# A change to a kernel

A Trainium2 kernel in raw Bass. Each change is traced through the code before it is run; then its result is given, and at the end why.

## The inputs

From the reference program:

~~~python
D_MODEL = 1024
BATCH = 1
SEQ = 256
DEPTH = 2
N_META = 16
EPS = 1e-6
GATE_CLAMP = 1.0 - 1e-6
CONV_DIM = D_MODEL // 2
CONV_K = 31
MLA_HEADS = D_MODEL // 128
Q_RANK = D_MODEL // 4
KV_RANK = D_MODEL // 8
NOPE_DIM = 64
ROPE_DIM = 32
V_DIM = 64
QK_DIM = NOPE_DIM + ROPE_DIM
ROPE_BASE = 10000.0
Q_BLOCK = 128
HGRN_HEADS = D_MODEL // 256
HGRN_DK = 128
HGRN_DV = (D_MODEL // 2) // HGRN_HEADS
HGRN_CHUNK = 64
D_FF = 4 * D_MODEL
N_BRANCH = 3
SPLIT_SIZES = (
    2 * CONV_DIM,
    Q_RANK,
    KV_RANK,
    ROPE_DIM,
    HGRN_HEADS * HGRN_DK,
    HGRN_HEADS * HGRN_DK,
    HGRN_HEADS * HGRN_DV,
    HGRN_HEADS * HGRN_DV,
    N_BRANCH * D_MODEL,
)
SPLIT_POINTS = tuple(int(s) for s in np.cumsum(SPLIT_SIZES)[:-1])
N_IN = int(sum(SPLIT_SIZES))
DEEPNORM_ALPHA = (2.0 * DEPTH) ** 0.25
DEEPNORM_BETA = (8.0 * DEPTH) ** -0.25
LN_EPS = 1e-5
N_ATTN_HEADS = 8
REL_BUCKETS = 32
REL_MAX_DIST = 2048
A_HEADS = 8
A_HEAD_DIM = D_MODEL // 16
A_BLOCK = 128
def setup_inputs(seed=0):
    out = dict(first_inputs(seed))
    for name, value in second_inputs(seed + 1).items():
        if name != "x":
            out[name + "_2"] = value
    return out
def setup_inputs(seed=0):
    import zlib
    import numpy as np
    out = dict(_drawn_inputs(seed))
    spreads = {}
    factors = {'conv_ln_b': 4.386,
     'q_a_norm_g': 3.512,
     'q_norm_g': 3.492,
     'k_norm_g': 3.84,
     'rel_bias_2': 4.632,
     'ab_conv_2': 2.825,
     'ab_head_norm_2': 34.105,
     'c_gate_b_2': 8.0,
     'c_cmp_pos_2': 4.663,
     'moe_br_g_2': 7.07,
     'moe_br_e_2': 26.068}
    for name, (base, spread) in spreads.items():
        noise = np.random.default_rng([zlib.crc32(name.encode()), seed]).standard_normal(out[name].shape)
        drawn = base * np.exp(spread * noise) if base else spread * noise
        out[name] = jnp.asarray(drawn.astype(out[name].dtype))
    for name, factor in factors.items():
        out[name] = (out[name] * factor).astype(out[name].dtype)
    return out
~~~

## The kernel

This version passes the check below. Parts that the changes do not touch are left out, as marked.

~~~python
from contextlib import ExitStack
import numpy as np
import concourse.bass as bass
from concourse import mybir
F32 = mybir.dt.float32
ALU = mybir.AluOpType
ACT = mybir.ActivationFunctionType
AX = mybir.AxisListType
D = 1024
KT = D // 128
DEPTH = 2
N_META = 16
SEQ = 256
T = SEQ + N_META
TOK1 = [(0, 128), (128, 128), (256, T - 256)]
TP = 288
# ... lines 17 to 19 left out
HEADS = 8
NOPE, ROPE, QK, VD = 64, 32, 96, 64
H4 = 4
SB, SS = 32, 4
NB = TP // SB
D_FF = 4 * D
FT = D_FF // 128
ALPHA = (2.0 * DEPTH) ** 0.25
# ... lines 28 to 30 left out
NEXP, EH = 16, D // 2
NEG = -1e30
A_SCALE, C_SCALE = 64 ** -0.5, 128 ** -0.5
CHUNK = 1024
RING = 12
def feature_chunks(w):
    k, m = w.shape
    return w.reshape(k // 128, 128, m // 128, 128).transpose(2, 1, 0, 3).reshape(m // 128, 128, k)
def grouped(w, n):
    t = feature_chunks(w)
    return t.reshape(t.shape[0] // n, n, 128, -1).transpose(0, 2, 1, 3).reshape(-1, 128, n * t.shape[2])
def token_chunks(w):
    return w.reshape(4, 2, 128, 512).transpose(0, 2, 1, 3).reshape(4, 128, 1024)
# ... lines 44 to 47 left out
def weight_stream(i):
    out = []
    for l in range(DEPTH):
        w = i["w_in"][l]
        at = np.cumsum([0, 1024, 256, 128, 32, 512, 512, 512, 512, 3072])
        conv, cq, ckv, rope, hq, hf, hi, hg, gate = (w[:, at[j] : at[j + 1]] for j in range(9))
# ... lines 54 to 60 left out
        gates = [feature_chunks(gate[:, g * D : (g + 1) * D]) for g in range(3)]
        out += [gates[0], grouped(i["w_conv_out"][l], 2), gates[2]]
        uq = i["w_uq"][l].reshape(2, 128, HEADS, QK).transpose(2, 1, 0, 3)
# ... lines 64 to 77 stand in the diff
    w = i["c_w_in_2"][0]
    kv = w[:, D : D + 1536].reshape(D, 3, 2, 256)
# ... lines 80 to 86 left out
    return np.concatenate(out, axis=0)
def experts(gate, up, down):
# ... lines 89 to 96 stand in the diff
        out[name] = (at, n)
        at += n
    return out, at
PARAMS, NPAR = layout(
# ... lines 101 to 106 left out
CONSTS, NCONST = layout([
# ... lines 108 to 173 left out
        self.eng, self.step, self.count, self.loop = eng, step, {}, None
    def __call__(self, ins, sem=None):
        sem = sem or self.step
# ... lines 177 to 181 left out
    def enter(self, i, per):
        self.loop, self.before = (i, per), dict(self.count)
    def leave(self, times):
        for name, n in self.loop[1].items():
            assert self.count.get(name, 0) - self.before.get(name, 0) == n, (name, self.count[name], self.before.get(name, 0))
            self.count[name] += n * (times - 1)
        self.loop = None
class Banks:
    def __init__(self, psum, full, free):
        self.psum, self.full, self.free = psum, full, free
        self.next, self.uses, self.of = 0, [0] * 8, {}
        self.loop = None
# ... lines 194 to 197 left out
        self.next, self.uses[b] = (b + 1) % 8, n + 1
        assert key not in self.of, key
# ... lines 200 to 205 left out
    def await_(self, eng, key, loop=None):
# ... lines 207 to 211 left out
    def await_read(self, eng, key, loop=None):
        b, n = self.of[key]
        eng.wait_ge(self.free[b], n + 1 if loop is None else n + 1 + loop)
def build_program(nc, stream, params, consts, x_in, out, scratch):
    n_chunks = stream.shape[0] // 128
    with ExitStack() as ctx:
        def sb(name, *shape):
            return ctx.enter_context(nc.sbuf_tensor(name, [128, *shape], F32))
        sems = {}
        def sem(name):
            if name not in sems:
                sems[name] = ctx.enter_context(nc.semaphore(name))
            return sems[name]
        ring = sb("ring", RING, CHUNK)
        XT = sb("XT", KT, T)
        HN = sb("HN", KT, T)
        SQ = sb("SQ", 8 * TP)
        PAR = sb("PAR", NPAR)
        CST = sb("CST", NCONST)
# ... lines 231 to 242 stand in the diff
            used[0] += n
            assert used[0] <= region.shape[1], (used[0], region.shape)
            if len(shape) == 2:
                return v.rearrange("p (a b) -> p a b", a=shape[0])
            if len(shape) == 3:
                return v.rearrange("p (a b c) -> p a b c", a=shape[0], b=shape[1])
            return v
        HC = at_region(4, T + CONV_K - 1)
        CO = at_region(4, T)
        HB = at_region(4, TP)
        HK = at_region(4, TP)
# ... lines 254 to 263 stand in the diff
        HD = [at_region(1024 + 4 * 256) for _ in range(2)]
        HA = [at_region(TP + 96) for _ in range(2)]
        HAT = at_region(3, 4, TP)
        first = used[0]
# ... lines 268 to 273 left out
        first = max(first, used[0])
        used[0] = work
        F1 = at_region(FT, T)
        OT = CO
        HO = HB
        used[0] = 0
        YT = MIX[:, :, :256]
# ... lines 281 to 285 left out
        BIN = at_region(8, 259)
# ... lines 287 to 308 stand in the diff
        def par(name, rows=128):
            at, n = PARAMS[name]
            return PAR[:rows, at : at + n]
# ... lines 312 to 317 left out
        HT = XT[:, :, N_META:T]
        banks = Banks(psum, [sem(f"bank_full{b}") for b in range(8)], [sem(f"bank_free{b}") for b in range(8)])
# ... lines 320 to 324 left out
        def _(pe):
# ... lines 326 to 337 left out
            def chunk():
# ... lines 339 to 342 left out
                value = 16 * (n // RING + 1)
                pe.wait_ge(arrived[n % RING], value if state["loop"] is None else value + 16 * state["loop"])
# ... lines 345 to 356 stand in the diff
                for c in range(4):
                    w = chunk()
                    for i, (lo, n) in enumerate(tiles):
                        for k in range(2):
# ... lines 361 to 376 stand in the diff
            def start():
# ... lines 378 to 395 stand in the diff
                    for j in range(4):
                        project((name, l, j), hn)
                tokens(("hi", l), lambda k, lo, n: HN[:, k, lo : lo + n], TOK1)
            def mla_in(l):
# ... lines 400 to 403 left out
            def conv_norm(l):
                pe.wait_ge(sem("conv_out"), l + 1)
                column_sums(("conv_mean", l), lambda k: CO[:, k, :], 4, T)
                pe.wait_ge(sem("conv_squares"), l + 1)
# ... lines 408 to 421 stand in the diff
                qq = d[:, 0:1024].rearrange("p (j h t) -> p j h t", j=8, h=4)
# ... lines 423 to 488 left out
            def att_values(l, p):
                dst, done = take("pv", l, p)
                for h in (2 * p, 2 * p + 1):
                    banks.await_read(pe, ("att_turned", l, h))
                    row = dst[64 * (h % 2) : 64 * (h % 2) + 64, :]
                    for s, (lo, k) in enumerate(TOK1):
                        b = (0, T, T + T - 128)[s]
# ... lines 496 to 527 stand in the diff
                    for k in range(KT):
                        mm(dst[:4, :256], PAR[:, at + 8 * k + 4 * g : at + 8 * k + 4 * g + 4], ht(k), k == 0, k == 7, done if k == 7 else None)
            def gate_rows():
                pe.wait_ge(sem("gate_rows"), 1)
# ... lines 532 to 573 left out
            def b_norm():
# ... lines 575 to 580 left out
                for g in range(2):
# ... lines 582 to 602 stand in the diff
# ... lines 603 to 607 left out
            def expert_gates(l):
                pe.wait_ge(sem("expert_gates"), 2 * l + 2)
# ... lines 610 to 613 left out
# ... lines 614 to 634 stand in the diff
                    project(("c_k", j), ht, 256)
# ... lines 636 to 702 left out
        def bc(ap, shape):
            return ap.to_broadcast(shape)
        SCALE_MLA = QK ** -0.5
        @block.scalar
        def _(act):
            lane = Lane(act, sem("scalar_step"))
            loop = {"v": None}
            def fn(dst, src, f, sem_=None, **kw):
                lane(nc.scalar.activation(dst, src, f, **kw), sem_)
# ... lines 712 to 714 left out
            def wait_bank(*key):
                return banks.await_(act, key, loop["v"])
            def evacuate(key, dst, n=T, f=ACT.Copy, rows=128, **kw):
                fn_free(dst, wait_bank(*key)[:rows, :n], f, key, **kw)
            def root(ap):
                fn(ap, ap, ACT.Sqrt, sem("root"))
# ... lines 721 to 741 stand in the diff
                for j in range(4):
                    evacuate(("conv_g", l, j), MIX[:, j, :], f=ACT.Sigmoid)
            def hgrn_in(l):
# ... lines 745 to 752 left out
            def mla_in(l):
                for j in range(2):
                    src = wait_bank("cq", l, j)
                    fn(SQ[:, T * (4 + j) : T * (5 + j)], src[:, :T], ACT.Square, sem("latent_squares") if j else None)
                    fn_free(CQ[:, j, :], src[:, :T], ACT.Copy, ("cq", l, j))
                src = wait_bank("ckv", l)
                fn(SQ[:, T * 6 : T * 7], src[:, :T], ACT.Square, sem("latent_squares"))
# ... lines 760 to 772 stand in the diff
                banks.await_read(act, ("conv_var", l))
# ... lines 774 to 780 stand in the diff
                fn(HB[:, :, :T], HB[:, :, :T], ACT.Ln, sem("logs"), scale=-1.0, bias=1.0)
                act.wait_ge(sem("strip_args"), l + 1)
                fn(HKK[:, :, :], HKK[:, :, :], ACT.Exp, sem("strip_exps"))
# ... lines 784 to 787 left out
            def hgrn_turn(l, i):
# ... lines 789 to 832 left out
            def ff1(l):
                for m in range(FT):
                    evacuate(("ff1", l, m), F1[:, m, :], f=ACT.Relu)
            def ab_in():
                for j in range(4):
                    evacuate(("aq", j), AQ[:, j, :], 256, scale=A_SCALE)
                for j in range(4):
# ... lines 840 to 852 stand in the diff
                fn(ROWS[:4, 5, :], ROWS[:4, 5, :], ACT.Ln, sem("forget_logs"), bias=1.0)
            def gate_rows():
# ... lines 855 to 857 left out
            def b_conv():
# ... lines 859 to 886 left out
            def b_norm():
                act.wait_ge(sem("b_centered"), 1)
                fn(SQ[:, :1024], YAB[:, 4:8, :].rearrange("p h t -> p (h t)"), ACT.Square, sem("b_squares"))
# ... lines 890 to 902 stand in the diff
                for i in range(2):
                    act.wait_ge(sem("group_max"), l + 1)
                    s = RT[:, 56 + 4 * i : 60 + 4 * i]
                    fn(s, RT[:, 20 * i : 20 * i + 4], ACT.Exp, sem("group_exps"), bias=RT[:, 42 + i : 43 + i], accum_out=RT[:, 44 + i : 45 + i])
                act.wait_ge(sem("top_gap"), l + 1)
                fn(RT[:, 46:48], RT[:, 46:48], ACT.Exp, sem("top_exps"))
            def expert_gates(l):
# ... lines 910 to 922 stand in the diff
# ... lines 923 to 962 left out
        def _(dve):
# ... lines 964 to 966 left out
            def tt(dst, a, b, op, done=None):
                lane(nc.vector.tensor_tensor(dst, a, b, op), done)
            def ts(dst, a, s1, s2, op0, op1=None, done=None):
                ins = nc.vector.tensor_scalar(dst, a, s1, s2, op0) if op1 is None else nc.vector.tensor_scalar(dst, a, s1, s2, op0, op1)
                lane(ins, done)
            def stt(dst, a, s, b, op0, op1, done=None):
                lane(nc.vector.scalar_tensor_tensor(dst, a, s, b, op0, op1), done)
            def ttr(dst, a, b, op0, op1, init, acc, done=None):
                lane(nc.vector.tensor_tensor_reduce(dst, a, b, 1.0, init, op0, op1, acc), done)
            def wait_bank(*key):
                return banks.await_(dve, key, loop["v"])
            def free(ins, *key):
                ins.then_inc(banks.freed(key), 1)
                banks.await_read(dve, key, loop["v"])
# ... lines 981 to 1009 left out
            def bias():
                for g in range(4):
                    src = wait_bank("bias", g)[:, :].rearrange("p (h c) -> p h c", h=2)
                    mask = bc(cst("causal", 128, 256)[:, None, :], [128, 2, 256])
                    count = bc(cst("logcount")[:, None, :], [128, 2, 256])
                    tt(BIAS_C[:, 2 * g : 2 * g + 2, :], src, mask, ALU.add)
                    free(nc.vector.tensor_tensor(BIAS_A[:, 2 * g : 2 * g + 2, :], src, count, ALU.add), "bias", g)
            def norm(r):
                mean_eps(("norm", r), RS[:, :T], T, D, EPS)
# ... lines 1019 to 1025 stand in the diff
                    banks.await_read(dve, ("conv_g", l, j))
                    free(nc.vector.tensor_tensor(HC[:, j, CONV_K - 1 :], src[:, :T], MIX[:, j, :], ALU.mult), "conv_a", l, j)
            def conv_taps(l):
                w, b = par(f"convw{l}"), par(f"convb{l}")
                for j in range(4):
                    for i in range(CONV_K):
# ... lines 1032 to 1034 left out
                        else:
                            stt(CO[:, j, :], x, wi, CO[:, j, :], ALU.mult, ALU.add, sem("conv_out") if (i, j) == (CONV_K - 1, 3) else None)
            def conv_norm(l):
                mean_eps(("conv_mean", l), MU[:, :T], T, 512, 0.0)
                tt(CO[:, :, :], CO[:, :, :], bc(MU[:, None, :T], [128, 4, T]), ALU.subtract, sem("conv_centered"))
# ... lines 1040 to 1053 stand in the diff
                    ts(HK[:, j, :T], HK[:, j, :T], ST[:, 4 * l + j : 4 * l + j + 1], None, ALU.mult)
                ts(HB[:, :, :T], HK[:, :, :T], CLAMP, None, ALU.min, done=sem("clamped"))
# ... lines 1056 to 1087 left out
            def hgrn_norm(l):
                for h in range(4):
                    mean_eps(("hgrn_var", l, h), HR[:, h, :], T, 128, EPS)
# ... lines 1091 to 1097 stand in the diff
                for k in range(2):
                    stt(CQ[:, k, :], CQ[:, k, :], par(f"qa{l}")[:, k : k + 1], RS[:, :T], ALU.mult, ALU.mult, sem("latents") if k else None)
# ... lines 1100 to 1102 left out
            def head_norm(l, which):
# ... lines 1104 to 1138 left out
                    free(nc.vector.tensor_tensor(XT[:, m, :], src[:, :T], XT[:, m, :], ALU.add), "mix_out", l, m)
# ... lines 1140 to 1142 left out
                    free(nc.vector.tensor_tensor(XT[:, m, :], src[:, :T], XT[:, m, :], ALU.add), "ff2", l, m)
# ... lines 1144 to 1154 left out
                ts(ROWS[:4, 1:3, :], ROWS[:4, 1:3, :], -1.0, None, ALU.mult, done=sem("gate_rows"))
# ... lines 1156 to 1214 left out
            def b_norm():
# ... lines 1216 to 1218 left out
                tt(y, y, AQ[:, 0:4, :], ALU.subtract, sem("b_centered"))
                for g in range(2):
                    mean_eps(("b_var", g), AQ[:, 2 * g : 2 * g + 2, :].rearrange("p h t -> p (h t)"), 512, 128, LN_EPS)
# ... lines 1222 to 1239 stand in the diff
                tt(scratch_, scratch_, bc(cst("rank")[:, None, :], s4), ALU.mult)
                lane(nc.vector.tensor_reduce(RT[:, 48:50], scratch_, AX.X, ALU.max))
                tt(dst, scratch_, bc(RT[:, 48:50, None], s4), ALU.is_equal)
            def router(l):
# ... lines 1244 to 1247 left out
                    free(nc.vector.tensor_copy(RT[:, 20 * i : 20 * i + 20], src[:, :20]), "router", l, i)
# ... lines 1249 to 1274 left out
                for i in range(2):
# ... lines 1276 to 1300 stand in the diff
                if s:
                    wait_bank("c_hidden", 0)
                pos = par("pos")
                for g in range(2):
                    x = BIN[:, 2 * s + g, :256].rearrange("p (c r) -> p r c", r=16)
                    for a in range(2):
                        pv = pos[:, 32 * s + 16 * a : 32 * s + 16 * a + 16, None]
# ... lines 1308 to 1374 left out
                    lane(nc.gpsimd.tensor_tensor(F1[:, m, :], F1[:, m, :], F1[:, m, :], ALU.mult), sem("squared"))
# ... lines 1376 to 1383 left out
        def _(sp):
# ... lines 1385 to 1396 left out
            for n in range(RING * rounds, n_chunks):
                sp.wait_ge(w_used, n - RING + 1)
                load(n, n % RING)
            for k in range(KT):
                sp.wait_ge(sem("ln_done"), KT * 3 + k + 1)
# ... lines 1402 to 1431 stand in the diff
        s += [("b_turn", h), ("b_values", h)]
    s += [("b_norm",)]
    for l in range(2):
        if l:
            s += [("c_in",), ("blocks", 0), ("compress", 0), ("blocks", 1), ("compress", 1), ("compress2",), ("c_scores", 0)]
# ... lines 1437 to 1443 stand in the diff
    from concourse.bass_utils import run_bass_kernel_spmd
# ... lines 1445 to 1455 left out
    scratch = nc.dram_tensor("bias_by_distance", (HEADS, 384), F32, kind="Internal").ap()
# ... lines 1457 to 1460 left out
~~~

## The check

Each version is built for the chip and then run in the instruction-level simulator with its race detector on. The run must end, and the outputs must be finite and agree with the reference within bounds. A version can fail by a data race, a semaphore race, a deadlock, NaN or inf, wrong values, a read of memory that it has not written, or a refusal by the build. The simulator fills memory that was never written with NaN and refuses most reads of bytes that still belong to an earlier tile.

## Change 1, to the kernel above

~~~diff
--- before.py
+++ after.py
@@ -64,14 +64,14 @@
         out += [padded(uq.reshape(2, 4, 128, 2 * QK).transpose(0, 2, 1, 3).reshape(2, 128, 8 * QK))]
         ukv = i["w_ukv"][l].reshape(128, HEADS, 2, 64).transpose(0, 2, 1, 3)
         out += [ukv.reshape(1, 128, 1024)]
-        out += [grouped(i["w_hgrn_out"][l], 2), gates[1], grouped(i["w_attn_out"][l], 2)]
+        out += [gates[1], grouped(i["w_hgrn_out"][l], 2), grouped(i["w_attn_out"][l], 2)]
         out += [feature_chunks(i["w_out"][l]), feature_chunks(i["w_ff1"][l])]
         f2 = feature_chunks(i["w_ff2"][l])
         out += [f2.reshape(KT, 128, 4, 1024).transpose(0, 2, 1, 3).reshape(-1, 128, 1024)]
     w = i["ab_w_in_2"][0]
     part = lambda j: w[:, 512 * j : 512 * j + 512]
     out += [feature_chunks(part(0)), feature_chunks(part(1)), token_chunks(part(2))]
-    out += [feature_chunks(part(3)), feature_chunks(part(4)), token_chunks(part(5)), feature_chunks(part(6))]
+    out += [feature_chunks(part(3)), feature_chunks(part(4)), feature_chunks(part(6)), token_chunks(part(5))]
     out += [feature_chunks(i["ab_w_out_2"][0])]
     moe = lambda l: experts(i["moe_w_gate_2"][l], i["moe_w_up_2"][l], i["moe_w_down_2"][l])
     out += [moe(0)]
@@ -89,8 +89,10 @@
     out = []
     for e in range(NEXP):
         g, u = feature_chunks(gate[e]), feature_chunks(up[e])
-        out += [np.stack([g, u], 1).reshape(8, 128, 1024), grouped(down[e], 2)]
-    return np.concatenate(out, axis=0)
+        out += [np.stack([g, u], 1).reshape(8, 128, 1024)]
+        if e:
+            out += [grouped(down[e - 1], 2)]
+    return np.concatenate([*out, grouped(down[-1], 2)], axis=0)
 def layout(widths):
     at, out = 0, {}
     for name, n in widths:
@@ -231,12 +233,12 @@
         BIAS_C = sb("BIAS_C", HEADS, 256)
         BIAS_A = sb("BIAS_A", HEADS, 256)
         MIX = sb("MIX", KT, T)
-        GATE = sb("GATE", KT, T)
+        GATES = [sb(f"GATE{b}", KT, T) for b in range(2)]
         RS = sb("RS", TP)
         MU = sb("MU", TP)
         psum = ctx.enter_context(nc.psum_tensor("psum", [128, 8, 512], F32))
         used = [0]
-        region = sb("region", (212000 - 4 * (RING * CHUNK + 4 * KT * T + 8 * TP + NPAR + NCONST + 16 * 256 + 2 * TP + 240 + 120 + 64)) // 4)
+        region = sb("region", (212000 - 4 * (RING * CHUNK + 5 * KT * T + 8 * TP + NPAR + NCONST + 16 * 256 + 2 * TP + 240 + 120 + 64)) // 4)
         def at_region(*shape):
             n = int(np.prod(shape))
             v = region[:, used[0] : used[0] + n]
@@ -254,10 +256,10 @@
         HQ = at_region(4, TP)
         HG = at_region(4, T)
         HV = at_region(3, 512)
-        HR = HV[:, :, :].rearrange("p a b -> p (a b)")[:, : 4 * T].rearrange("p (h t) -> p h t", h=4)
+        HR = HK[:, :, :T]
         CQ = at_region(2, T)
         CKV = at_region(T)
-        MV = at_region(3, 512)
+        MV = HV
         KR = at_region(T)
         work = used[0]
         HKK = at_region(4, TP)
@@ -287,22 +289,22 @@
         BC = at_region(8, 256)
         SBO = at_region(4, 256)
         YAB = at_region(KT, 256)
-        ROWS = at_region(8, 256)
+        ROWS = SQ[:, :2048].rearrange("p (r t) -> p r t", r=8)
         COLS = at_region(16)
-        P = [at_region(2, 256) for _ in range(4)]
+        P = [GATES[1][:, :, :].rearrange("p k t -> p (k t)")[:, 512 * j : 512 * j + 512].rearrange("p (i t) -> p i t", i=2) for j in range(4)]
         PT = [at_region(384) for _ in range(4)]
         PC = [at_region(2, 16) for _ in range(2)]
         PCT = [at_region(256) for _ in range(2)]
         KC = at_region(30)
         VC = at_region(2, 128)
         CG = at_region(2, 24)
-        BLK = ROWS[:, 0:4, :].rearrange("p a b -> p (a b)")[:, :960].rearrange("p (i n) -> p i n", i=32)
+        BLK = at_region(960).rearrange("p (i n) -> p i n", i=32)
         CHID = BC
         used[0] = mixer
         GB = at_region(NEXP, 256)
         GATT = at_region(256)
         SGM = at_region(4, 256)
-        HE = at_region(4, 256)
+        HE = [at_region(4, 256) for _ in range(2)]
         SM = sb("SM", 240)
         RT = sb("RT", 120)
         ST = sb("ST", 64)
@@ -345,12 +347,14 @@
                 return ring[:, n % RING, :]
             def take(*key):
                 return banks.take(pe, key), banks.filled(key)
-            def project(key, x, n=T, chunks=1):
+            def project(key, x, n=T, chunks=1, ready=None):
                 dst, done = take(*key)
                 for c in range(chunks):
                     w = chunk()
                     for k in range(KT):
                         last = c == chunks - 1 and k == KT - 1
+                        if ready is not None:
+                            ready(8 * c + k)
                         mm(dst[:, :n], w[:, 128 * k : 128 * k + 128], x(8 * c + k), c + k == 0, last, done if last else None)
             def tokens(key, x, tiles):
                 dsts = [take(*key, i) for i in range(len(tiles))]
@@ -361,16 +365,20 @@
                             last = c == 3 and k == 1
                             mm(dsts[i][0][:n, :], x(2 * c + k, lo, n), w[:, 512 * k : 512 * k + 512],
                                c + k == 0, last, dsts[i][1] if last else None)
-            def half_projects(key, x, n):
-                for c in range(4):
+            def half_projects(key, x, n, parts=range(4), ready=None):
+                for c in parts:
                     w = chunk()
                     for j in range(2):
                         dst, done = take(*key, 2 * c + j)
                         for k in range(4):
+                            if ready is not None and (c, j) == (parts[0], 0):
+                                ready(k)
                             mm(dst[:, :n], w[:, 512 * j + 128 * k : 512 * j + 128 * k + 128], x(k), k == 0, k == 3, done if k == 3 else None)
-            def column_sums(key, x, kt, n):
+            def column_sums(key, x, kt, n, ready=None):
                 dst, done = take(*key)
                 for k in range(kt):
+                    if ready is not None:
+                        ready(k)
                     mm(dst[:, :n], ones(128, 128), x(k), k == 0, k == kt - 1, done if k == kt - 1 else None)
             sq = lambda k, n=T: SQ[:, n * k : n * k + n]
             hn = lambda k: HN[:, k, :]
@@ -378,18 +386,18 @@
                 pe.wait_ge(sem("loaded"), 48)
                 dst, done = take("bucket_bias")
                 mm(dst[:HEADS, :384], PAR[:BUCKETS, PARAMS["rel"][0] : PARAMS["rel"][0] + HEADS], cst("bucket", rows=BUCKETS), done=done)
+            def till(name, before):
+                return lambda k: pe.wait_ge(sem(name), before + k + 1)
             def bias():
                 pe.wait_ge(sem("hankel"), 16)
                 for g in range(4):
                     dst, done = take("bias", g)
                     mm(dst[:, :], cst("flip"), SQ[:, 512 * g : 512 * g + 512], done=done)
             def norm(r):
-                pe.wait_ge(sem("norm_squares"), r + 1)
-                column_sums(("norm", r), sq, KT, T)
+                column_sums(("norm", r), sq, KT, T, till("norm_squares", KT * r))
             def conv_in(l):
-                pe.wait_ge(sem("normed"), 2 * l + 1)
-                for j in range(4):
-                    project(("conv_a", l, j), hn)
+                for j in range(4):
+                    project(("conv_a", l, j), hn, ready=None if j else till("normed", KT * 2 * l))
                     project(("conv_g", l, j), hn)
             def hgrn_in(l):
                 for name in ("hf", "hq", "hg"):
@@ -408,14 +416,10 @@
                 column_sums(("conv_var", l), sq, 4, T)
             def gate(l, b, m):
                 project(("gate", l, b, m), hn)
-            def branch_out(l, b):
-                src, ready = ((CO, "conv_done"), (HO, "hgrn_done"), (OT, None))[b]
-                if ready:
-                    pe.wait_ge(sem(ready), l + 1)
-                else:
-                    for p in range(4):
-                        banks.await_read(pe, ("pv", l, p))
-                half_projects(("branch", l, b), lambda k: src[:, k, :T], T)
+            def branch_out(l, b, c):
+                src, name = ((CO, "conv_done"), (HO, "hgrn_done"), (OT, None))[b]
+                ready = till(name, 4 * l) if name else lambda k: banks.await_read(pe, ("pv", l, k))
+                half_projects(("branch", l, b), lambda k: src[:, k, :T], T, (c,), None if c else ready)
             def hgrn_block(l, i):
                 pe.wait_ge(sem("decayed"), NB * l + i + 1)
                 d = HD[i % 2]
@@ -496,32 +500,29 @@
                         mm(row[:, lo:T], MV[:k, s, 64 * h : 64 * h + 64], PT2[h % 2][:k, b : b + T - lo], s == 0, s == 2,
                            done if (h % 2, s) == (1, 2) else None)
             def mix_out(l):
-                pe.wait_ge(sem("mixed"), KT * (l + 1))
                 for m in range(KT):
-                    project(("mix_out", l, m), lambda k: MIX[:, k, :])
+                    project(("mix_out", l, m), lambda k: MIX[:, k, :], ready=None if m else till("mixed", KT * l))
             def ff1(l):
-                pe.wait_ge(sem("normed"), 2 * l + 2)
                 for m in range(FT):
-                    project(("ff1", l, m), hn)
+                    project(("ff1", l, m), hn, ready=None if m else till("normed", KT * (2 * l + 1)))
             def ff2(l):
-                pe.wait_ge(sem("squared"), FT * (l + 1))
                 for m in range(KT):
-                    project(("ff2", l, m), lambda k: F1[:, k, :], chunks=4)
+                    project(("ff2", l, m), lambda k: F1[:, k, :], chunks=4, ready=None if m else till("squared", FT * l))
             ht = lambda k: HT[:, k, :]
             ht_tok = lambda k, lo, n: HT[:, k, lo : lo + n]
             TOK2 = [(0, 128), (128, 128)]
             def ab_in():
-                banks.await_read(pe, ("ff2", DEPTH - 1, KT - 1))
                 for name in ("aq", "ak"):
                     for j in range(4):
-                        project((name, j), ht, 256)
+                        project((name, j), ht, 256, ready=lambda k: banks.await_read(pe, ("ff2", DEPTH - 1, k)) if (name, j) == ("aq", 0) else None)
                 tokens(("av",), ht_tok, TOK2)
-            def ab_in2():
-                for j in range(8):
-                    project(("bqk", j), ht, 256)
+            def bqk_in(j):
+                project(("bqk", j), ht, 256)
+            def bo_in(j):
+                project(("bo", j), ht, 256)
+            def bv_in():
                 tokens(("bv",), ht_tok, TOK2)
-                for j in range(4):
-                    project(("bo", j), ht, 256)
+            def if_in():
                 at = PARAMS["wif"][0]
                 for g in range(2):
                     dst, done = take("if", g)
@@ -582,21 +583,19 @@
                     dst, done = take("b_var", g)
                     mm(dst[:, :], ones(128, 128), SQ[:, 512 * g : 512 * g + 512], done=done)
             def y_out(l):
-                if l == 0:
-                    pe.wait_ge(sem("y_ready"), 1)
-                    banks.await_read(pe, ("a_pv", 3))
-                else:
-                    banks.await_read(pe, ("c_pv", HEADS - 1))
+                def ready(k):
+                    if l:
+                        banks.await_read(pe, ("c_pv", k))
+                    elif k < 4:
+                        banks.await_read(pe, ("a_pv", k))
+                    else:
+                        pe.wait_ge(sem("y_ready"), k - 3)
                 for m in range(KT):
-                    project(("y_out", l, m), lambda k: YAB[:, k, :], 256)
+                    project(("y_out", l, m), lambda k: YAB[:, k, :], 256, ready=None if m else ready)
             def layer_norm(r):
-                if r % 2:
-                    pe.wait_ge(sem("moe_done"), r // 2 + 1)
-                else:
-                    banks.await_read(pe, ("y_out", r // 2, KT - 1))
-                column_sums(("ln_mean", r), ht, KT, 256)
-                pe.wait_ge(sem("ln_squares"), r + 1)
-                column_sums(("ln_var", r), lambda k: sq(k, 256), KT, 256)
+                ready = till("moe_done", KT * (r // 2)) if r % 2 else lambda k: banks.await_read(pe, ("y_out", r // 2, k))
+                column_sums(("ln_mean", r), ht, KT, 256, ready)
+                column_sums(("ln_var", r), lambda k: sq(k, 256), KT, 256, till("ln_squares", KT * r))
             def router(l):
                 pe.wait_ge(sem("ln_done"), KT * (2 * l + 1))
                 at = PARAMS[f"router{l}"][0]
@@ -614,21 +613,31 @@
                 for e in range(NEXP):
                     dst, done = take("gate_row", l, e)
                     mm(dst[:, :256], ident(16)[:, e : e + 1].to_broadcast([16, 128]), GATT[:16, :], done=done)
+            def gate_up(key):
+                for j in range(4):
+                    project((*key, "gate", j), ht, 256)
+                    project((*key, "up", j), ht, 256)
+            def down(key, buffer, count):
+                half_projects((*key, "down"), lambda k: HE[buffer][:, k, :], 256, ready=lambda k: pe.wait_ge(sem("hidden"), count + k + 1))
+            def moe_first(l):
+                pe.wait_ge(sem("ln_done"), KT * (2 * l + 1))
+                gate_up(("moe", l, 0))
             def moe(l):
-                with pe.Fori(0, NEXP) as e:
-                    state["loop"], banks.loop = e, 2 * e
-                    for j in range(4):
-                        project(("moe_gate", l, j), ht, 256)
-                        project(("moe_up", l, j), ht, 256)
-                    pe.wait_ge(sem("hidden"), (4 * NEXP + 4) * l + 8 + 4 * e)
-                    half_projects(("moe_down", l), lambda k: HE[:, k, :], 256)
+                first = (4 * NEXP + 8) * l + 8
+                with pe.Fori(0, NEXP // 2 - 1) as i:
+                    state["loop"], banks.loop = 2 * i, 4 * i
+                    for j in range(2):
+                        gate_up(("moe", l, 1 + j))
+                        down(("moe", l, j), j, first + 4 * j + 8 * i)
                 state["loop"] = banks.loop = None
-                state["n"] += RING * (NEXP - 1)
-                banks.uses = [n + 2 * (NEXP - 1) for n in banks.uses]
+                state["n"] += RING * 2 * (NEXP // 2 - 2)
+                banks.uses = [n + 4 * (NEXP // 2 - 2) for n in banks.uses]
+                gate_up(("moe", l, NEXP - 1))
+                for e in (NEXP - 2, NEXP - 1):
+                    down(("moe", l, e), e % 2, first + 4 * e)
             def c_in():
-                pe.wait_ge(sem("ln_done"), KT * 2)
-                for j in range(4):
-                    project(("c_src", j), ht, 256)
+                for j in range(4):
+                    project(("c_src", j), ht, 256, ready=None if j else till("ln_done", KT))
                 for j in range(8):
                     project(("c_q", j), ht, 256)
                 for j in range(4):
@@ -721,21 +730,23 @@
             def start():
                 act.wait_ge(sem("lower_bound_args"), 1)
                 fn(ST[:, 8:16], ST[:, 8:16], ACT.Exp, sem("lower_bound_exps"))
-            def bias():
+            def hankel():
+                wait_bank("norm", 2 * DEPTH - 1)
+                hankel_ = bass.AP(scratch.tensor, 0, [[1, 128], [384, HEADS], [1, 256]])
+                act.dma_start(SQ[:, : 8 * 256].rearrange("p (h c) -> p h c", h=8), hankel_).then_inc(sem("hankel"), 16)
+            def store_bias():
                 banks.await_read(act, ("bucket_bias",))
                 act.dma_start(scratch, MIX[:HEADS, 0:2, :].rearrange("p a b -> p (a b)")[:, :384]).then_inc(sem("bias_stored"), 16)
                 act.wait_ge(sem("bias_stored"), 16)
-                hankel = bass.AP(scratch.tensor, 0, [[1, 128], [384, HEADS], [1, 256]])
-                act.dma_start(SQ[:, : 8 * 256].rearrange("p (h c) -> p h c", h=8), hankel).then_inc(sem("hankel"), 16)
             def norm(r):
                 if r == 0:
                     act.wait_ge(sem("loaded"), 48)
-                    wait_bank("bias", 3)
-                elif r % 2:
-                    banks.await_read(act, ("mix_out", r // 2, KT - 1))
-                else:
-                    banks.await_read(act, ("ff2", r // 2 - 1, KT - 1))
-                fn(SQ[:, : KT * T], XT[:, :, :].rearrange("p k t -> p (k t)"), ACT.Square, sem("norm_squares"))
+                for k in range(KT):
+                    if r % 2:
+                        banks.await_read(act, ("mix_out", r // 2, k))
+                    elif r:
+                        banks.await_read(act, ("ff2", r // 2 - 1, k))
+                    fn(SQ[:, T * k : T * k + T], XT[:, k, :], ACT.Square, sem("norm_squares"))
                 banks.await_read(act, ("norm", r))
                 root(RS[:, :T])
             def conv_in(l):
@@ -760,13 +771,11 @@
                 fn_free(CKV[:, :], src[:, :T], ACT.Copy, ("ckv", l))
                 fn_free(KR[NOPE:QK, :], wait_bank("rope", l)[NOPE:QK, :T], ACT.Copy, ("rope", l))
             def gate(l, b, m):
-                if b == 0 and l:
-                    act.wait_ge(sem("mixed"), KT * (l - 1) + m + 1)
-                elif b == 1:
+                if b == 2:
                     banks.await_read(act, ("branch", l, 0, m))
-                elif b == 2:
-                    act.wait_ge(sem("gated"), KT * l + m + 1)
-                evacuate(("gate", l, b, m), GATE[:, m, :], f=ACT.Sigmoid)
+                elif l:
+                    act.wait_ge(sem(("mixed", "gated")[b]), KT * (l - 1) + m + 1)
+                evacuate(("gate", l, b, m), GATES[b % 2][:, m, :], f=ACT.Sigmoid)
             def conv_norm(l):
                 act.wait_ge(sem("conv_centered"), l + 1)
                 fn(SQ[:, : 4 * T], CO[:, :, :].rearrange("p k t -> p (k t)"), ACT.Square, sem("conv_squares"))
@@ -774,7 +783,7 @@
                 root(RS[:, :T])
                 act.wait_ge(sem("conv_scaled"), l + 1)
                 for j in range(4):
-                    fn(CO[:, j, :], CO[:, j, :], ACT.Silu, sem("conv_done") if j == 3 else None,
+                    fn(CO[:, j, :], CO[:, j, :], ACT.Silu, sem("conv_done"),
                        scale=par(f"clng{l}")[:, j : j + 1], bias=par(f"clnb{l}")[:, j : j + 1])
             def hgrn_prep(l):
                 act.wait_ge(sem("clamped"), l + 1)
@@ -840,13 +849,13 @@
                     evacuate(("ak", j), AK[:, j, :], 256)
                 for i in range(2):
                     evacuate(("av", i), AV[:, i, :], 512)
-            def ab_in2():
-                for j in range(8):
-                    evacuate(("bqk", j), BIN[:, j, 3:259], 256)
+            def bqk_in(j):
+                evacuate(("bqk", j), BIN[:, j, 3:259], 256)
+            def bv_in():
                 for i in range(2):
                     evacuate(("bv", i), BV[:, i, :], 512)
-                for j in range(4):
-                    evacuate(("bo", j), SBO[:, j, :], 256, ACT.Sigmoid)
+            def bo_in(j):
+                evacuate(("bo", j), SBO[:, j, :], 256, ACT.Sigmoid)
             def b_gates():
                 act.wait_ge(sem("forget_abs"), 1)
                 fn(ROWS[:4, 5, :], ROWS[:4, 5, :], ACT.Exp, scale=-1.0)
@@ -890,13 +899,14 @@
                 banks.await_read(act, ("b_var", 1))
                 root(AQ[:, 0:4, :])
             def layer_norm(r):
-                act.wait_ge(sem("ln_centered"), r + 1)
-                fn(SQ[:, :2048].rearrange("p (k t) -> p k t", k=KT), HT, ACT.Square, sem("ln_squares"))
+                for k in range(KT):
+                    act.wait_ge(sem("ln_centered"), KT * r + k + 1)
+                    fn(SQ[:, 256 * k : 256 * k + 256], HT[:, k, :], ACT.Square, sem("ln_squares"))
                 banks.await_read(act, ("ln_var", r))
                 root(RS[:, :256])
-                act.wait_ge(sem("ln_scaled"), r + 1)
                 l, j = r // 2, r % 2
                 for k in range(KT):
+                    act.wait_ge(sem("ln_scaled"), KT * r + k + 1)
                     fn(HT[:, k, :], HT[:, k, :], ACT.Identity, sem("ln_done"),
                        scale=par(f"lng{j}_{l}")[:, k : k + 1], bias=par(f"lnb{j}_{l}")[:, k : k + 1])
             def router(l):
@@ -910,13 +920,20 @@
                 evacuate(("gates_turned", l), GATT[:16, :], 256, rows=16)
                 for e in range(NEXP):
                     evacuate(("gate_row", l, e), GB[:, e, :], 256)
+            def silu_gates(key, j, loop_):
+                for t in range(4):
+                    act.wait_ge(sem("hidden"), j + t + 1 if loop_ is None else j + t + 1 + loop_)
+                    evacuate((*key, "gate", t), SGM[:, t, :], 256, ACT.Silu)
+            def moe_first(l):
+                silu_gates(("moe", l, 0), (4 * NEXP + 8) * l + 4, None)
             def moe(l):
-                with act.Fori(0, NEXP) as e:
-                    loop["v"] = 2 * e
-                    for j in range(4):
-                        act.wait_ge(sem("hidden"), (4 * NEXP + 4) * l + j + 1 + 4 * e)
-                        evacuate(("moe_gate", l, j), SGM[:, j, :], 256, ACT.Silu)
+                first = (4 * NEXP + 8) * l + 8
+                with act.Fori(0, NEXP // 2 - 1) as i:
+                    loop["v"] = 4 * i
+                    for j in range(2):
+                        silu_gates(("moe", l, 1 + j), first + 4 * j, 8 * i)
                 loop["v"] = None
+                silu_gates(("moe", l, NEXP - 1), first + 4 * (NEXP - 2), None)
             def c_in():
                 for j in range(4):
                     evacuate(("c_src", j), BIN[:, j, :256], 256)
@@ -1019,7 +1036,7 @@
                 reciprocal_root(RS[:, :T])
                 g = par(f"norm{1 + r % 2}{r // 2}")
                 for k in range(KT):
-                    stt(HN[:, k, :], XT[:, k, :], g[:, k : k + 1], RS[:, :T], ALU.mult, ALU.mult, sem("normed") if k == KT - 1 else None)
+                    stt(HN[:, k, :], XT[:, k, :], g[:, k : k + 1], RS[:, :T], ALU.mult, ALU.mult, sem("normed"))
             def conv_in(l):
                 for j in range(4):
                     src = wait_bank("conv_a", l, j)
@@ -1040,14 +1057,14 @@
                 mean_eps(("conv_var", l), RS[:, :T], T, 512, EPS)
                 reciprocal_root(RS[:, :T])
                 tt(CO[:, :, :], CO[:, :, :], bc(RS[:, None, :T], [128, 4, T]), ALU.mult, sem("conv_scaled"))
-            def branch_out(l, b):
-                for m in range(KT):
+            def branch_out(l, b, c):
+                gate_ = GATES[b % 2]
+                for m in (2 * c, 2 * c + 1):
                     src = wait_bank("branch", l, b, m)
                     banks.await_read(dve, ("gate", l, b, m))
-                    dst = GATE if b else MIX
-                    free(nc.vector.tensor_tensor(dst[:, m, :], src[:, :T], GATE[:, m, :], ALU.mult), "branch", l, b, m)
+                    free(nc.vector.tensor_tensor((gate_ if b else MIX)[:, m, :], src[:, :T], gate_[:, m, :], ALU.mult), "branch", l, b, m)
                     if b:
-                        tt(MIX[:, m, :], MIX[:, m, :], GATE[:, m, :], ALU.add, sem(("gated", "mixed")[b - 1]))
+                        tt(MIX[:, m, :], MIX[:, m, :], gate_[:, m, :], ALU.add, sem(("gated", "mixed")[b - 1]))
             def hgrn_prep(l):
                 for j in range(4):
                     banks.await_read(dve, ("hf", l, j))
@@ -1091,7 +1108,7 @@
                 reciprocal_root(HR)
                 tt(HO[:, :, :T], HO[:, :, :T], HR, ALU.mult)
                 for h in range(4):
-                    stt(HO[:, h, :T], HO[:, h, :T], par(f"hn{l}")[:, h : h + 1], HG[:, h, :], ALU.mult, ALU.mult, sem("hgrn_done") if h == 3 else None)
+                    stt(HO[:, h, :T], HO[:, h, :T], par(f"hn{l}")[:, h : h + 1], HG[:, h, :], ALU.mult, ALU.mult, sem("hgrn_done"))
             def mla_norm(l):
                 mean_eps(("cq_var", l), RS[:, :T], T, 256, EPS)
                 reciprocal_root(RS[:, :T])
@@ -1222,18 +1239,19 @@
                 reciprocal_root(AQ[:, 0:4, :])
                 tt(y, y, AQ[:, 0:4, :], ALU.mult)
                 for h in range(4):
-                    stt(YAB[:, 4 + h, :], YAB[:, 4 + h, :], par("abhead")[:, h : h + 1], SBO[:, h, :], ALU.mult, ALU.mult, sem("y_ready") if h == 3 else None)
+                    stt(YAB[:, 4 + h, :], YAB[:, 4 + h, :], par("abhead")[:, h : h + 1], SBO[:, h, :], ALU.mult, ALU.mult, sem("y_ready"))
             def y_out(l):
                 for m in range(KT):
                     src = wait_bank("y_out", l, m)
                     free(nc.vector.scalar_tensor_tensor(HT[:, m, :], HT[:, m, :], ALPHA, src[:, :256], ALU.mult, ALU.add), "y_out", l, m)
             def layer_norm(r):
-                shape = [128, KT, 256]
                 mean_eps(("ln_mean", r), MU[:, :256], 256, D, 0.0)
-                tt(HT, HT, bc(MU[:, None, :256], shape), ALU.subtract, sem("ln_centered"))
+                for k in range(KT):
+                    tt(HT[:, k, :], HT[:, k, :], MU[:, :256], ALU.subtract, sem("ln_centered"))
                 mean_eps(("ln_var", r), RS[:, :256], 256, D, LN_EPS)
                 reciprocal_root(RS[:, :256])
-                tt(HT, HT, bc(RS[:, None, :256], shape), ALU.mult, sem("ln_scaled"))
+                for k in range(KT):
+                    tt(HT[:, k, :], HT[:, k, :], RS[:, :256], ALU.mult, sem("ln_scaled"))
             def first_of(dst, x, top, scratch_):
                 s4 = [128, 2, 4]
                 tt(scratch_, x, bc(top, s4), ALU.is_equal)
@@ -1276,25 +1294,44 @@
                     e = SM[:, 200 + 16 * i : 216 + 16 * i].rearrange("p (g j) -> p g j", g=4)
                     tt(e, bc(RT[:, 64 + 4 * i : 68 + 4 * i, None], [128, 4, 4]), bc(RT[:, None, 104 + 4 * i : 108 + 4 * i], [128, 4, 4]),
                        ALU.mult, sem("expert_gates"))
+            def hidden(key, buffer, gate_):
+                for j in range(4):
+                    src = wait_bank(*key, "up", j)
+                    free(nc.vector.tensor_tensor(HE[buffer][:, j, :], src[:, :256], gate_, ALU.mult), *key, "up", j)
+                    banks.await_read(dve, (*key, "gate", j), loop["v"])
+                    tt(HE[buffer][:, j, :], HE[buffer][:, j, :], SGM[:, j, :], ALU.mult, sem("hidden"))
+            def add_output(key):
+                for m in range(KT):
+                    src = wait_bank(*key, "down", m)
+                    free(nc.vector.tensor_tensor(YT[:, m, :], src[:, :256], YT[:, m, :], ALU.add), *key, "down", m)
+            def moe_start(l):
+                for j in range(8):
+                    ts(YT[:, j, :], HT[:, j, :], ALPHA, None, ALU.mult, done=sem("hidden"))
+            def moe_first(l):
+                for j in range(4):
+                    src = wait_bank("moe", l, 0, "up", j)
+                    banks.await_read(dve, ("moe", l, 0, "gate", j))
+                    free(nc.vector.tensor_tensor(HE[0][:, j, :], src[:, :256], SGM[:, j, :], ALU.mult), "moe", l, 0, "up", j)
+            def moe_hidden(l):
+                banks.await_read(dve, ("gate_row", l, 0))
+                for j in range(4):
+                    tt(HE[0][:, j, :], HE[0][:, j, :], GB[:, 0, :], ALU.mult, sem("hidden"))
+                banks.await_read(dve, ("gate_row", l, NEXP - 1))
             def moe(l):
-                banks.await_read(dve, ("gate_row", l, NEXP - 1))
-                for j in range(4):
-                    ts(YT[:, 2 * j : 2 * j + 2, :], HT[:, 2 * j : 2 * j + 2, :], ALPHA, None, ALU.mult, done=sem("hidden"))
                 gates = GB[:, :, :].rearrange("p e t -> p (e t)")
-                with dve.Fori(0, NEXP) as e:
-                    loop["v"] = 2 * e
-                    lane.enter(e, {"hidden": 4})
-                    for j in range(4):
-                        src = wait_bank("moe_up", l, j)
-                        free(nc.vector.tensor_tensor(HE[:, j, :], src[:, :256], gates[:, bass.ds(256 * e, 256)], ALU.mult), "moe_up", l, j)
-                        banks.await_read(dve, ("moe_gate", l, j), loop["v"])
-                        tt(HE[:, j, :], HE[:, j, :], SGM[:, j, :], ALU.mult, sem("hidden"))
-                    for m in range(KT):
-                        src = wait_bank("moe_down", l, m)
-                        free(nc.vector.tensor_tensor(YT[:, m, :], src[:, :256], YT[:, m, :], ALU.add), "moe_down", l, m)
-                    lane.leave(NEXP)
+                with dve.Fori(0, NEXP // 2 - 1) as i:
+                    loop["v"] = 4 * i
+                    lane.enter(i, {"hidden": 8})
+                    for j in range(2):
+                        hidden(("moe", l, 1 + j), (1 + j) % 2, gates[:, bass.ds(512 * i + 256 * (1 + j), 256)])
+                        add_output(("moe", l, j))
+                    lane.leave(NEXP // 2 - 1)
                 loop["v"] = None
-                lane(nc.vector.tensor_copy(HT, YT[:, :, :]), sem("moe_done"))
+                hidden(("moe", l, NEXP - 1), 1, GB[:, NEXP - 1, :])
+                for e in (NEXP - 2, NEXP - 1):
+                    add_output(("moe", l, e))
+                for k in range(KT):
+                    lane(nc.vector.tensor_copy(HT[:, k, :], YT[:, k, :]), sem("moe_done"))
             def blocks(s):
                 for g in range(2):
                     banks.await_read(dve, ("c_src", 2 * s + g))
@@ -1402,30 +1439,36 @@
                 sp.dma_start(out[:, k, :], HT[:, k, :]).then_inc(sem("stored"), 16)
             sp.wait_ge(sem("stored"), 16 * KT)
 def schedule():
-    s = [("start",), ("bias",)]
+    s = [("start",), ("norm", 0), ("store_bias",)]
     for l in range(DEPTH):
-        s += [("norm", 2 * l), ("conv_in", l), ("hgrn_in", l), ("mla_in", l), ("hgrn_prep", l), ("conv_taps", l)]
-        s += [("gate", l, 0, m) for m in range(KT)]
-        s += [("conv_norm", l), ("branch_out", l, 0), ("mla_norm", l)]
+        s += [("norm", 2 * l)] if l else []
+        s += [("conv_in", l), ("conv_taps", l), ("hgrn_in", l), ("mla_in", l), ("conv_norm", l), ("mla_norm", l), ("hgrn_prep", l)]
+        s += [("gate", l, 0, m) for m in range(KT)] + [("branch_out", l, 0, c) for c in range(4)]
         s += [("hgrn_args", l, 0)]
         for i in range(NB):
             s += [("hgrn_args", l, i + 1)] if i + 1 < NB else []
-            s += [("hgrn_block", l, i)]
             s += [("gate", l, 1, i)] if i < KT else []
-            s += [("hgrn_turn", l, i)]
-        s += [("hgrn_values", l), ("mla_up", l), ("hgrn_norm", l), ("branch_out", l, 1), ("head_norm", l, 0), ("head_norm", l, 1)]
-        s += [("att_scores", l, 0)]
+            s += [("hgrn_block", l, i), ("hgrn_turn", l, i)]
+        s += [("hgrn_values", l), ("mla_up", l), ("hgrn_norm", l)]
+        s += [("gate", l, 2, m) for m in range(4)] + [("head_norm", l, 0)]
+        s += [("gate", l, 2, m) for m in range(4, 6)] + [("head_norm", l, 1)]
+        s += [("gate", l, 2, m) for m in range(6, 8)] + [("att_scores", l, 0)]
         for h in range(HEADS):
             s += [("att_scores", l, h + 1)] if h + 1 < HEADS else []
-            s += [("gate", l, 2, h), ("att_norm", l, h), ("att_turn", l, h)]
+            s += [] if h % 2 else [("branch_out", l, 1, h // 2)]
+            s += [("att_norm", l, h), ("att_turn", l, h)]
             s += [("att_values", l, h // 2)] if h % 2 else []
-        s += [("branch_out", l, 2), ("mix_out", l), ("norm", 2 * l + 1), ("ff1", l), ("ff2", l)]
-    s += [("ab_in",), ("ab_in2",), ("b_gates",), ("b_conv",), ("gate_rows",), ("a_scores", 0)]
+        s += [("branch_out", l, 2, c) for c in range(4)] + [("mix_out", l), ("norm", 2 * l + 1)]
+        s += [("hankel",)] if l == DEPTH - 1 else []
+        s += [("ff1", l)]
+        s += [("bias",)] if l == DEPTH - 1 else []
+        s += [("ff2", l)]
+    s += [("ab_in",), ("a_scores", 0)]
     for h in range(HEADS):
         s += [("a_scores", h + 1)] if h + 1 < HEADS else []
-        s += [("a_norm", h), ("a_turn", h)]
+        s += [("bqk_in", h), ("a_norm", h), ("a_turn", h)]
         s += [("a_values", h // 2)] if h % 2 else []
-    s += [("b_scores", 0)]
+    s += [("if_in",), ("b_gates",)] + [("bo_in", j) for j in range(4)] + [("b_conv",), ("gate_rows",), ("bv_in",), ("b_scores", 0)]
     for h in range(H4):
         s += [("b_norm_weights", h)]
         s += [("b_scores", h + 1)] if h + 1 < H4 else []
@@ -1437,7 +1480,8 @@
             for h in range(HEADS):
                 s += [("c_scores", h + 1)] if h + 1 < HEADS else []
                 s += [("c_norm", h), ("c_turn", h), ("c_values", h)]
-        s += [("y_out", l), ("layer_norm", 2 * l), ("router", l), ("expert_gates", l), ("moe", l), ("layer_norm", 2 * l + 1)]
+        s += [("y_out", l), ("layer_norm", 2 * l), ("router", l), ("moe_start", l), ("moe_first", l), ("expert_gates", l), ("moe_hidden", l), ("moe", l)]
+        s += [("layer_norm", 2 * l + 1)]
     return s
 def kernel(**inputs):
     from concourse import bacc, mybir as _mybir
~~~

### Trace

**1. The diff, in order.**
- Weight stream: `gates[1]` goes before `w_hgrn_out`; part(6) before part(5); expert e-1's `down` after expert e's gate/up.
- Buffers: `GATES` x2; `HR` on HK; `MV` on HV; `ROWS` on SQ; `P` on GATES[1]; BLK gets its own space; HE x2.
- `ready` callbacks give per-k waits; `branch_out` is split by c.
- Per-k counts: norm_squares, normed, conv_done, hgrn_done, y_ready, ln_centered, ln_squares, ln_scaled, moe_done.
- Bias: `store_bias` early, `hankel` after norm 3.
- The MoE is software pipelined; the schedule is reordered.

**2. Is each weight chunk consumed in stream order?**
After `mla_up` (uq, ukv) the schedule issues `gate(l,2,0..7)`, then `branch_out(l,1,c)` at h = 0, 2, 4, 6, then `branch_out(l,2,c)`. The stream has gates[1], hgrn_out, attn_out, so they agree. In the second part, bqk takes parts 3 and 4, `bo_in` part 6 and `bv_in` part 5, matching. Experts stream as gu0, gu1, d0, gu2, d1, ..., gu15, d14, d15. PE issues gu0, then loop pairs (gu1,d0),(gu2,d1) up to (gu14,d13), then gu15, d14, d15. Equal.

**3. MoE loop arithmetic.**
`Fori(0, NEXP // 2 - 1)` runs 7 trips. Each consumes 8+4+8+4 = 24 chunks, two ring rounds: `state["loop"] = 2 * i`. It takes 32 banks, four uses per bank: `4 * i`. Afterwards the code adds RING*2*6 and 4*6, the six trips not traced. Consistent.

**4. The `hidden` count.**
`moe_start` adds 8, `moe_hidden` 4, and fifteen more experts 60: 72 = 4*16+8. Expert e, part k reaches 72l+8+4e+k+1. PE waits `first + 4*j + 8*i + k + 1` for e = 2i+j: trip 0 gives 9 for e=0, trip 3 gives 33 for e=6, and the tail uses `first + 4*e`. ACT, before overwriting SGM for e = 1+2i+j, waits for e-1 part t: `first + 4*j + t + 1 + 8*i`. The tail uses 4*14. All agree, and `lane.enter(i, {"hidden": 8})` matches two sets of four.

**5. HE buffers.**
Can DVE overwrite HE[0] for e=2 while down(0) reads it? `add_output(("moe", l, 0))` precedes `hidden(... 2 ...)` on DVE and awaits all eight down banks. HE[1] for e=3 likewise follows add_output(1). The slice `512*i + 256*(1+j)` ends at 3584 = 14*256, within GB.

**6. Bank cycle in the MoE.**
gu1 needs banks released by gate_row evacuations. down(0) needs gu1's banks freed by `hidden(1)`, which needs SGM after hidden(0), already produced. gu2 needs down(0)'s banks, freed by add_output(0) after hidden(1). The chain advances.

**7. `moe_first` before `expert_gates`.**
PE waits `ln_done` 8(2l+1). DVE `moe_start` reads HT after router banks, which PE fills after that wait, so ACT's normalised HT is visible. ACT's first SGM write waits 72l+5 or more, met by `moe_start`. GB[0] is read after `await_read(dve, ("gate_row", l, 0))`; the loop comes after gate_row 15 is awaited.

**8. Gates.**
`GATES[0]` serves b=0 and b=2, and `GATES[1]` b=1. gate(l,2,m) waits for branch(l,0,m) to be read; in layer 1, gate 0 waits `mixed` m+1 and gate 1 waits `gated` m+1. DVE increments those after its last read of the same plane. P occupies 2048 of GATES[1]'s 2176 columns, after both layers.

**9. Per-k counts.**
norm_squares 8r+k+1; normed 16l and 8(2l+1); mixed 8l; squared 32l; conv_done and hgrn_done 4l; y_ready k-3 for k = 4..7; moe_done 8(r//2); ln sems 8r; c_in `till("ln_done", KT)` gives 9..16. Each matches the increments. `half_projects` waits only in its first part, which visits all four k, so later parts are covered. ACT's norm square of XT plane k waits for the bank release carried by DVE's add into that plane.

**10. SQ sharing.**
Does the Hankel DMA overwrite squares in use? `wait_bank("norm", 2 * DEPTH - 1)` means PE has finished reading them. PE waits `hankel` 16, the full count the Trainium skill requires for a landed DMA, before `bias`. No norm square falls between. ROWS is filled after `if_in`, later on PE than `bias`; b_norm overwrites rows 0-3 after the b heads. The bodies of `b_conv` and `gate_rows` are partly left out, so other SQ use there is not visible.

**11. Bias store.**
ACT stores MIX to DRAM and waits `bias_stored` 16 before its own `conv_g` evacuations overwrite MIX. The later Hankel read is after that wait on the same sequencer.

**12. HV, HK aliases.**
`mla_up` writes MV after its matmuls, which PE runs after the last `hgrn_values`; the Trainium skill states that matmuls start and complete in program order. HR is now in HK, so `hgrn_norm` does not land on MV. HR covers only :T and is reached as a strided 3-D view, legal on DVE and ACT. Other HK readers in `hgrn_args` precede on the schedule.

**13. Attention bank cycle.**
At even h, DVE meets `branch_out(l,1,h//2)` before `att_norm(h)`. Could PE's branch take need a bank still holding scores(h)? att_turned has one key per head and pv one per pair. With two banks per head of scores, S2 = 0,1, T1 = 2, V = 3, S3 = 4,5, branch = 6,7: no reuse of S2. With three, branch would be 8,9 and reuse S2, a cycle if DVE's `att_norm` must free it. The score takes are left out, so this is open, not a finding.

**14. layer_norm.**
DVE subtracts only after the ln_mean bank is full, hence after PE read every HT plane; it scales only after ln_var, hence after every square. ACT waits `ln_scaled` per plane.

**15. Space.**
GATES takes 2176 more columns, and the region formula subtracts `5 * KT * T`. MV returns 1536, P and ROWS 4096; BLK costs 960 and the second HE 1024. NPAR and NCONST are unseen, so no total can be formed.

**16. Weighing.**
No visible line fails. The riskiest new access is the HE/SGM reuse across pipelined experts, closed by `add_output` before the next `hidden` and by the SGM wait in `silu_gates`. Residual risks are the attention bank count, hidden SQ uses and space. The forecast is a pass.

Verdict before the run: it passes the check (chance of passing: 73 in 100).

### Result

The version passed the check.

## Why change 1 passed

A near version deadlocked:

~~~text
DeadlockException: Deadlock detected!
simulate(): machine quiescent with 41 timeline(s) still parked — deadlock:
  core 0 I-11488: parked on SemWait { wait: SyncWait { sync_type: semaphore, id: 108, ant_name: Some("bank_free0"), wait_mode: sem_ge_imm, wait_value: Some(73), wait_reg: None }, receive_overhead_ns: 11 }
  core 0 I-13147: parked on SemWait { wait: SyncWait { sync_type: semaphore, id: 96, ant_name: Some("barrier_Pool_Activation_PE_DVE_SP_gather"), wait_mode: sem_ge_imm, wait_value: Some(4), wait_reg: None }, receive_overhead_ns: 8 }
[cut]
~~~

From that version to this one:

~~~diff
--- before.py
+++ after.py
@@ -1308,7 +1308,14 @@
                 for j in range(8):
                     ts(YT[:, j, :], HT[:, j, :], ALPHA, None, ALU.mult, done=sem("hidden"))
+            def moe_first(l):
+                for j in range(4):
+                    src = wait_bank("moe", l, 0, "up", j)
+                    banks.await_read(dve, ("moe", l, 0, "gate", j))
+                    free(nc.vector.tensor_tensor(HE[0][:, j, :], src[:, :256], SGM[:, j, :], ALU.mult), "moe", l, 0, "up", j)
             def moe_hidden(l):
+                banks.await_read(dve, ("gate_row", l, 0))
+                for j in range(4):
+                    tt(HE[0][:, j, :], HE[0][:, j, :], GB[:, 0, :], ALU.mult, sem("hidden"))
                 banks.await_read(dve, ("gate_row", l, NEXP - 1))
-                hidden(("moe", l, 0), 0, GB[:, 0, :])
             def moe(l):
                 gates = GB[:, :, :].rearrange("p e t -> p (e t)")
~~~

The delicate place is expert 0's start. On PE `moe_first` takes eight of the eight banks (four gate, four up), and `expert_gates` then takes a bank for each of the 16 `gate_row` keys, so it needs the up banks back. Only DVE frees those, in `moe_first`: `free(nc.vector.tensor_tensor(HE[0][:, j, :], src[:, :256], SGM[:, j, :], ALU.mult), "moe", l, 0, "up", j)`. The schedule puts it before `expert_gates`, and it does not use `GB`. The row factor is applied later, in `moe_hidden`, after `gate_row` 0 is read.

The near version freed those banks inside `hidden(("moe", l, 0), 0, GB[:, 0, :])`, after `banks.await_read(dve, ("gate_row", l, NEXP - 1))`. DVE waited for the last row, the rows waited for PE, and PE waited for up banks that DVE held. The message shows a wait for `bank_free0` to reach 73. It names no engine or tile: it can be PE asking for a bank that an up tile holds, or DVE in `await_read` for the last row, which waits on a `bank_free` semaphore too. The other line shown is a barrier, likely a consequence.

The rule comes from the code: `Banks.take` cycles eight banks, `self.next, self.uses[b] = (b + 1) % 8, n + 1`, and each reuse depends on a release. The simulator pass settles nothing about the chip.

The trace in hindsight. The forecast was right, but the deciding cycle was not closed. Step 6 starts from "banks released by gate_row evacuations" without asking how the gate rows get banks. Step 7 examines `moe_first` before `expert_gates` for HT, SGM and GB, not for the up banks.

False: step 5, "ends at 3584 = 14*256". With i = 6 and j = 1 the slice starts at 512*6 + 256*2 = 3584 and ends at 3840 = 15*256, still within `GB`'s 4096.

Step 13 tried two bank counts per head, because the score takes are left out; the pass settles that no such cycle occurs. Step 10 left other SQ uses open, step 12 rested on left-out `mla_up` and `hgrn_args`, and step 15's space doubt is settled by the build.

To carry over. When work is moved ahead in a kernel with rotating PSUM banks, follow each early-taken bank to the instruction that frees it, and check that this instruction does not wait for a later result that itself needs one of those banks.
